# A change to a kernel

A Trainium2 kernel in raw Bass. Each change is traced through the code before it is run; then its result is given, and at the end why.

## The inputs

From the reference program:

~~~python
D_MODEL = 2048
BATCH = 1
SEQ = 256
DEPTH = 2
N_MIXERS = 2
N_HEADS = 16
Q_LORA = 512
KV_LORA = 512
QK_NOPE = 128
QK_ROPE = 64
V_HEAD = 128
QK_HEAD = QK_NOPE + QK_ROPE
ROPE_THETA = 10000.0
Q_BLOCK = 128
POOL_WINDOWS = (2, 4, 8, 16)
N_POOL_GROUPS = len(POOL_WINDOWS)
POOL_GROUP = D_MODEL // N_POOL_GROUPS
D_FF = 4 * D_MODEL
EPS = 1e-6
N_ATTN_LAYERS = (DEPTH + 1) // 2
N_POOL_LAYERS = DEPTH // 2
kernel_name = "hybrid_mla_multiscale_pool_sqrelu"
_drawn_inputs = setup_inputs
def setup_inputs(seed: int = 0) -> dict:
    key = jax.random.key(seed)
    ks = jax.random.split(key, 16)
    f32 = jnp.float32
    def nrm(k, shape, fan_in):
        return jax.random.normal(k, shape, f32) * (fan_in ** -0.5)
    def gain(k, shape):
        return 1.0 + 0.05 * jax.random.normal(k, shape, f32)
    na, nb, nl = N_ATTN_LAYERS, N_POOL_LAYERS, DEPTH
    return {
        "x": jax.random.normal(ks[0], (BATCH, SEQ, D_MODEL), f32),
        "positions": jnp.broadcast_to(jnp.arange(SEQ, dtype=jnp.int32), (BATCH, SEQ)),
        "ln_mix": gain(ks[1], (nl, D_MODEL)),
        "ln_mlp": gain(ks[2], (nl, D_MODEL)),
        "w_dqkv": nrm(ks[3], (na, D_MODEL, Q_LORA + KV_LORA + QK_ROPE), D_MODEL),
        "q_norm": gain(ks[4], (na, Q_LORA)),
        "kv_norm": gain(ks[5], (na, KV_LORA)),
        "w_uq": nrm(ks[6], (na, Q_LORA, N_HEADS * QK_HEAD), Q_LORA),
        "w_ukv": nrm(ks[7], (na, KV_LORA, N_HEADS * (QK_NOPE + V_HEAD)), KV_LORA),
        "w_o": nrm(ks[8], (na, N_HEADS * V_HEAD, D_MODEL), N_HEADS * V_HEAD),
        "w_pool": nrm(ks[9], (nb, N_POOL_GROUPS, POOL_GROUP, POOL_GROUP), POOL_GROUP),
        "pool_scale": gain(ks[10], (nb, D_MODEL)),
        "w_up": nrm(ks[11], (nl, D_MODEL, D_FF), D_MODEL),
        "w_down": nrm(ks[12], (nl, D_FF, D_MODEL), D_FF),
        "final_norm": gain(ks[13], (D_MODEL,)),
    }
def setup_inputs(seed=0):
    import zlib
    import numpy as np
    out = dict(_drawn_inputs(seed))
    spreads = {}
    factors = {'q_norm': 5.788, 'kv_norm': 3.883, 'pool_scale': 5.312}
    for name, (base, spread) in spreads.items():
        noise = np.random.default_rng([zlib.crc32(name.encode()), seed]).standard_normal(out[name].shape)
        drawn = base * np.exp(spread * noise) if base else spread * noise
        out[name] = __import__('jax').numpy.asarray(drawn.astype(out[name].dtype))
    for name, factor in factors.items():
        out[name] = (out[name] * factor).astype(out[name].dtype)
    return out
~~~

## The kernel

This version passes the check below. Parts that the changes do not touch are left out, as marked.

~~~python
import math
from contextlib import ExitStack
import numpy as np
import concourse.bass as bass
from concourse import mybir
F32 = mybir.dt.float32
F32R = mybir.dt.float32r
I32 = mybir.dt.int32
ALU = mybir.AluOpType
ACT = mybir.ActivationFunctionType
P = 128
D_MODEL = 2048
SEQ = 256
NT = SEQ // P
KT = D_MODEL // P
N_HEADS = 16
LORA = 512
LT = LORA // P
NOPE = 128
ROPE = 64
HALF = ROPE // 2
QK_HEAD = NOPE + ROPE
V_HEAD = 128
GH = 4
GROUPS = N_HEADS // GH
# ... lines 26 to 34 left out
SLABS = D_MODEL // COLS
FF_SLABS = D_FF // COLS
FB = COLS // P
U_DQKV = 0
U_ATT = U_DQKV + 2 * KT // 2
U_WO = U_ATT + 8 * GROUPS
U_MLP = (U_WO + SLABS * KT // 2, 0)
# ... lines 42 to 52 left out
GAIN_COL = (0, 2 * KT, KT, 3 * KT)
Q_GAIN = 4 * KT
N_GAINS = 4 * KT + 2 * LT
# ... lines 56 to 61 left out
def trunk(nc, x, positions, ln_mix, ln_mlp, w_dqkv, q_norm, kv_norm, w_uq, w_ukv, w_o,
          w_pool, pool_scale, w_up, w_down, final_norm, shape_consts, band_consts, out):
    ctx = ExitStack()
    with ctx:
        def sb(name, shape, dt=F32):
            return ctx.enter_context(nc.sbuf_tensor(name, shape, dt))
        def sem(name):
            return ctx.enter_context(nc.semaphore(name))
        resid = sb("resid", [P, NT, D_MODEL])
# ... lines 71 to 73 left out
        xt = sb("xt", [P, KT, 2 * SEQ], F32R)
        xt2 = sb("xt2", [P, KT, 2 * SEQ], F32R)
        mid = sb("mid", [P, 2, FB, 2 * SEQ], F32R)
        scratch = sb("scratch", [P, 2 * D_MODEL])
# ... lines 78 to 82 left out
        consts = sb("consts", [P, 3 * P + 1])
        gain_col = sb("gain_col", [P, N_GAINS])
        small = sb("small", [P, 96])
        ps = ctx.enter_context(nc.psum_tensor("ps", [P, 8, COLS], F32))
        ident = consts[:, 0:P]
        causal = consts[:, P:3 * P]
        inv_freq = consts[:, 3 * P:3 * P + 1]
        latent_t = mid[:, :, :, :].rearrange("p a b c -> p (a b) c")
        q_t = xt2[:, 0:4, :]
        k_t = xt2[:, 4:8, :]
        v_hi = xt2[:, 8:10, :]
        v_lo = xt2[:, 10:12, :]
        qr_t = xt2[:, 12:14, :]
        kr_t = xt2[:, 14:16, :]
        turned_into = (xt, xt2, xt, xt2)
        latent = scratch[:, 0:2 * NT * LORA].rearrange("p (t n) -> p t n", t=NT)
        tail_raw = early[:, 0:KT * ROPE].rearrange("p (k c) -> p k c", k=KT)
        tail_hi = q_t[:, 0:2, :].rearrange("p a (k c) -> p (a k) c", c=ROPE)
        tail_lo = q_t[:, 2:4, :].rearrange("p a (k c) -> p (a k) c", c=ROPE)
        k_rope = early[:, KT * ROPE:KT * ROPE + 512].rearrange("p (t a r j) -> p t a r j", t=NT, a=2, r=4)
        pos_i = early[:, 8 * P:8 * P + SEQ].bitcast(I32)
        gain_rows = early[0:N_GAINS, 11 * P:12 * P]
# ... lines 105 to 107 left out
        fold_s = [scratch[:, s * 1024:(s + 1) * 1024].rearrange("p (b n) -> p b n", b=FB) for s in (2, 3)]
        rot_b = scratch[:, 1024:1536].rearrange("p (a n) -> p a n", a=2)
        rot_x = scratch[:, 1536:2048].rearrange("p (a n) -> p a n", a=2)
        rot_c = scratch[:, 3072:3584].rearrange("p (a n) -> p a n", a=2)
        rot_s = scratch[:, 3584:4096].rearrange("p (a n) -> p a n", a=2)
        squares_out = scratch[:, 1024:2048].rearrange("p (t n) -> p t n", t=NT)
        pool_gained = scratch[:, 0:1024].rearrange("p (t n) -> p t n", t=NT)
        pool_sums = [scratch[:, s * 1024:(s + 1) * 1024].rearrange("p (t n) -> p t n", t=NT) for s in (2, 3)]
        result = scratch[:, :].rearrange("p (t n) -> p t n", t=NT)
        sumsq = small[:, 0:8].rearrange("p (t s) -> p t s", t=NT)
# ... lines 118 to 132 left out
        consts_in, gains_in, pos_in, tail_in = sem("consts_in"), sem("gains_in"), sem("pos_in"), sem("tail_in")
# ... lines 134 to 136 left out
        gains_turned, gains_ready, eps_set = sem("gains_turned"), sem("gains_ready"), sem("eps_set")
# ... lines 138 to 147 left out
        c_scaled, c_turned, ct_hi_made, ct_made = sem("c_scaled"), sem("c_turned"), sem("ct_hi_made"), sem("ct_made")
        kr_copied, kr_turned = sem("kr_copied"), sem("kr_turned")
        table_step, angles_made, tables_made = sem("table_step"), sem("angles_made"), sem("tables_made")
        rot_low, rot_step, rot_made, rot_hi, rotated = (sem("rot_low"), sem("rot_step"), sem("rot_made"),
                                                        sem("rot_hi"), sem("rotated"))
        r_summed = sem("r_summed")
        q_low, q_summed, q_hi, q_made = sem("q_low"), sem("q_summed"), sem("q_hi"), sem("q_made")
        k_low, k_summed, k_hi, k_made = sem("k_low"), sem("k_summed"), sem("k_hi"), sem("k_made")
# ... lines 156 to 159 left out
        o_done, o_low, o_summed, o_hi, o_made = (sem("o_done"), sem("o_low"), sem("o_summed"),
# ... lines 161 to 163 left out
        @block.sync
        def _(sp):
            def load(c, source, dyn=0, width=COLS):
                if c >= RAW_SLOTS:
                    sp.wait_ge(lo_made, 2 * (c - RAW_SLOTS) + 2 + dyn)
# ... lines 169 to 180 stand in the diff
                         .rearrange("(k p) n -> p k n", p=P)).then_inc(tail_in, 16)
            uq = rows(w_uq[0], 0).rearrange("p k (h c) -> p k h c", h=N_HEADS)
            ukv = rows(w_ukv[0], 0).rearrange("p k (h c) -> p k h c", h=N_HEADS)
            def load_heads(c, w, h0, c0, width, dyn, h_dyn):
                if c >= RAW_SLOTS:
                    sp.wait_ge(lo_made, 2 * (c - RAW_SLOTS) + 2 + dyn)
                for k in range(LT):
                    dst = weight_raw[:, c % RAW_SLOTS, k, 0:GH * width].rearrange("p (h c) -> p h c", h=GH)
                    sp.dma_start(dst, w[:, k, bass.ds(h_dyn + h0, GH), c0:c0 + width]).then_inc(
# ... lines 190 to 195 left out
            with sp.Fori(0, GROUPS) as g:
                load_group(U_ATT // 2, g * 8, g * GH)
            for slab in range(SLABS):
                for c in range(4):
                    load(U_WO // 2 + 4 * slab + c, rows(w_o[0], 4 * P * c)[:, :, slab * COLS:(slab + 1) * COLS])
# ... lines 201 to 208 left out
            def load_mlp(layer):
                c = U_MLP[layer] // 2
                load_up(layer, c, 0)
                with sp.Fori(0, FF_SLABS // 2 - 1) as i:
# ... lines 213 to 221 left out
            for g in range(SLABS):
                load(U_POOL // 2 + g, rows(w_pool[0, g], 0))
            load_mlp(1)
            for half in range(2):
                cols = slice(half * D_MODEL // 2, (half + 1) * D_MODEL // 2)
                for t, made in enumerate((final_t0, final_t1)):
                    sp.wait_ge(made, half + 1)
                    sp.dma_start(out[0, t * P:(t + 1) * P, cols], result[:, t, cols]).then_inc(out_done, 16)
            sp.wait_ge(out_done, 16 * 2 * NT)
        @block.gpsimd
        def _(pool):
            pool.dma_start(pos_i, positions.to_broadcast([P, SEQ])).then_inc(pos_in, 16)
            pool.dma_start(row_gain[:, :], pool_scale.to_broadcast([P, D_MODEL])).then_inc(scale_in, 16)
            pool.wait_ge(probs_turned, GROUPS)
# ... lines 236 to 240 left out
            for s in range(SLABS - 1):
                pool.wait_ge(squared, NT * (4 * SLABS + s + 1))
                for t in range(NT):
# ... lines 244 to 248 left out
        def raw_ready(v):
            c = v // 2
            per = lambda j: 16 * LT if U_ATT // 2 <= j < U_WO // 2 else 16
# ... lines 252 to 256 left out
        def is_rope(v):
            return U_ATT <= v < U_WO and (v - U_ATT) % 8 in (4, 5)
        @block.scalar
        def _(act):
# ... lines 261 to 272 left out
            def position(k, dyn=0, raw_dyn=0):
                split(k + LEAD, dyn, raw_dyn)
            def squares(n, s):
# ... lines 276 to 279 left out
                if n + s > 0:
                    act.wait_ge(squared, NT * (SLABS * n + s))
                if n > 0 and s == 0:
                    act.wait_ge(totalled, n)
                for t in range(NT):
# ... lines 285 to 288 left out
                nc.scalar.activation(root, total, ACT.Sqrt, bias=eps, scale=1.0 / D_MODEL).then_inc(rooted, 1)
            def turn_hi(n, s):
                for k in range(4 * s, 4 * s + 4):
                    act.wait_ge(turned, 8 * n + k // 2 + 1)
                    bank = TURN_BANK[n][s] + k // 2 % 2
# ... lines 294 to 300 stand in the diff
                                         scale=rstd[:, t:t + 1], accum_out=c_sumsq[:, j, t:t + 1]).then_inc(c_squared, 1)
                act.wait_ge(c_squared, 2 * j + 2)
                nc.scalar.activation(c_root[:, j, :], c_sumsq[:, j, :], ACT.Sqrt, bias=eps,
                                     scale=1.0 / LORA).then_inc(c_rooted, 1)
                act.wait_ge(c_scale_made, j + 1)
# ... lines 306 to 316 stand in the diff
                nc.scalar.copy(fold_b[side], ps[:, 4 * side:4 * side + 4, SEQ:2 * SEQ]).then_inc(low, 1)
# ... lines 318 to 328 stand in the diff
            for s in range(SLABS):
# ... lines 330 to 336 stand in the diff
            for k in range(U_DQKV + 4, U_ATT):
                position(k)
                if k == 5:
                    act.wait_ge(tail_in, 16)
                    nc.scalar.copy(tail_hi, tail_raw).then_inc(tail_hi_made, 1)
                if k == 6:
                    act.wait_ge(angles_made, 1)
                    for a in range(2):
                        nc.scalar.activation(sin_t[:, a, :], rot_c[:, 0, :], ACT.Sin).then_inc(tables_made, 1)
# ... lines 346 to 353 stand in the diff
                    last = nc.scalar.activation(k_rope[:, t, :, r, :],
# ... lines 355 to 370 stand in the diff
                nc.scalar.copy(v_hi[:, :, :], ps[:, 6:8, :]).then_inc(v_hi_made, 1)
            def exps(g, dyn=0):
                act.wait_ge(neg_max_made, g + 1 + dyn)
                for h in range(GH):
                    for t in range(NT):
                        i = NT * h + t
                        part = probs[:, h, SCORE_COLS[t][0]:SCORE_COLS[t][1]]
                        nc.scalar.activation(part, part, ACT.Exp, bias=neg_max[:, i:i + 1], scale=SCALE,
                                             accum_out=row_sum[:, i:i + 1]).then_inc(exp_made, 1)
            def pt_round(g, dyn=0):
# ... lines 381 to 423 stand in the diff
                    squares(1, (k - U_WO) // 8 - 1)
                    turn_hi(1, (k - U_WO) // 8 - 1)
            def mlp(layer, norm_index):
                s0 = layer * FF_SLABS
                def up(b, s, dyn=0, raw_dyn=0):
                    side = 0 if s == 0 else 1
                    for k in range(8):
                        position(b + k, dyn, raw_dyn)
# ... lines 432 to 436 left out
                def square_hi(s, s_dyn=0):
                    round_hi(s0 + s, s_dyn, up_squared, mid[:, s % 2, :, 0:SEQ], fold_s[1], up_hi)
                def down(b, s_up, dyn=0, raw_dyn=0, s_dyn=0):
                    for k in range(8):
                        position(b + k, dyn, raw_dyn)
# ... lines 442 to 462 left out
            for k in range(U_POOL, U_MLP[1]):
                position(k)
# ... lines 465 to 479 left out
            act.wait_ge(gained, NT * SLABS)
            for half in range(2):
                cols = slice(half * D_MODEL // 2, (half + 1) * D_MODEL // 2)
                nc.scalar.activation(result[:, 0, cols], resid[:, 0, cols], ACT.Copy,
                                     scale=rstd[:, 0:1]).then_inc(final_t0, 1)
        @block.vector
        def _(dve):
            def as_f32(a):
                return a.bitcast(F32)
            def split(v, dyn=0):
# ... lines 490 to 492 left out
                if is_rope(v):
                    for (dst, src), (hi, _) in zip(rope_views(weight_lo, v, raw_of(v)),
                                                   rope_views(weight_hi, v, raw_of(v))):
                        last = nc.vector.tensor_tensor(dst, src, as_f32(hi), ALU.subtract)
                else:
                    last = nc.vector.tensor_tensor(weight_lo[:, v % LEAD, :, :], raw_of(v),
                                                   as_f32(weight_hi[:, v % LEAD, :, :]), ALU.subtract)
                last.then_inc(lo_made, 1)
            def position(k, dyn=0):
                split(k + LEAD, dyn)
            def mean_square(n):
                dve.wait_ge(squared, NT * SLABS * (n + 1))
# ... lines 505 to 516 left out
            def turn_lo(n, s):
                for k in range(4 * s, 4 * s + 4):
                    dve.wait_ge(xt_hi_made, KT * n + k // 2 * 2 + 2)
# ... lines 520 to 525 left out
            def c_norm(j):
                dve.wait_ge(c_rooted, j + 1)
                nc.vector.reciprocal(c_rstd[:, j, :], c_root[:, j, :]).then_inc(c_rstd_made, 1)
                dve.wait_ge(c_rstd_made, j + 1)
                nc.vector.tensor_tensor(c_scale[:, j, :], c_rstd[:, j, :], rstd, ALU.mult).then_inc(c_scale_made, 1)
                for k in range(LT):
                    dve.wait_ge(ct_hi_made, LT * j + k // 2 * 2 + 2)
# ... lines 533 to 539 stand in the diff
                steps = [0]
                def then_wait(instruction):
                    steps[0] += 1
                    instruction.then_inc(table_step, 1)
                    dve.wait_ge(table_step, steps[0])
# ... lines 545 to 547 left out
                dve.wait_ge(consts_in, 16)
# ... lines 549 to 554 left out
                for part in (TWO_PI_B, TWO_PI_C):
                    then_wait(nc.vector.scalar_tensor_tensor(out=r, in0=turns, scalar=-part, in1=r,
                                                             op0=ALU.mult, op1=ALU.add))
                then_wait(nc.vector.tensor_scalar(shifted, r, 0.5 * math.pi, None, ALU.add))
                then_wait(nc.vector.tensor_scalar(wrap, shifted, math.pi, -2.0 * math.pi, ALU.is_gt, ALU.mult))
# ... lines 560 to 565 stand in the diff
                nc.vector.tensor_tensor(rot_x[:, 0, :], rot_c[:, 0, :], rot_s[:, 1, :], ALU.subtract)
                nc.vector.tensor_tensor(rot_x[:, 1, :], rot_c[:, 1, :], rot_s[:, 0, :],
                                        ALU.add).then_inc(rot_made, 1)
                dve.wait_ge(rot_hi, n + 1 + dyn)
                nc.vector.tensor_tensor(dst[:, :, SEQ:2 * SEQ], rot_x, as_f32(dst[:, :, 0:SEQ]),
                                        ALU.subtract).then_inc(rotated, 1)
            def fold_sum(n, dyn, low, summed, side):
                dve.wait_ge(low, n + 1 + dyn)
                nc.vector.tensor_tensor(fold_s[side], ps[:, 4 * side:4 * side + 4, 0:SEQ], fold_b[side],
                                        ALU.add).then_inc(summed, 1)
            def subtract_hi(n, dyn, value, dst, hi, made):
# ... lines 577 to 593 stand in the diff
                                        ALU.subtract).then_inc(v_made, 1)
            def mask_scores(g, dyn=0):
                for h in range(GH):
                    if h % 2 == 0:
                        dve.wait_ge(scores_done, 2 * g + h // 2 + 1 + dyn * 2)
                        nc.vector.memset(step_mark[:, h // 2:h // 2 + 1], 0.0)
                    for t in range(NT):
                        lo, hi = SCORE_COLS[t]
                        i = NT * h + t
                        nc.vector.tensor_tensor_reduce(
                            out=probs[:, h, lo:hi], in0=ps[:, 4 + h, lo:hi], in1=causal[:, (1 - t) * P:2 * P],
                            scale=1.0, scalar=-3.4e38, op0=ALU.add, op1=ALU.max,
                            accum_out=row_max[:, i:i + 1]).then_inc(scores_masked, 1)
                dve.wait_ge(scores_masked, 8 * (g + 1) + dyn * 8)
                nc.vector.tensor_scalar(neg_max, row_max, -SCALE, None, ALU.mult).then_inc(neg_max_made, 1)
            def normalise(g, dyn=0):
                dve.wait_ge(exp_made, 8 * (g + 1) + dyn * 8)
                nc.vector.reciprocal(inv_sum, row_sum).then_inc(inv_made, 1)
                dve.wait_ge(inv_made, g + 1 + dyn)
                for h in range(GH):
                    for t in range(NT):
                        i = NT * h + t
                        part = probs[:, h, SCORE_COLS[t][0]:SCORE_COLS[t][1]]
                        nc.vector.tensor_scalar(part, part, inv_sum[:, i:i + 1], None, ALU.mult).then_inc(probs_made, 1)
            def pt_low(g, dyn=0):
                dve.wait_ge(pt_hi_made, 2 * (g + 1) + dyn * 2)
                nc.vector.tensor_tensor(p_t[:, :, 2 * P:4 * P], ps[:, 0:4, 0:2 * P], as_f32(p_t[:, :, 0:2 * P]),
# ... lines 621 to 650 stand in the diff
                    dve.wait_ge(slab_read, s + s_dyn)
                for t in range(NT):
                    cols = resid[:, t, n * COLS:(n + 1) * COLS]
                    sums = ps[:, bank + 2 * (n % 2) + t, :]
                    if scale is None:
                        last = nc.vector.tensor_tensor(cols, sums, cols, ALU.add)
                    else:
                        last = nc.vector.scalar_tensor_tensor(out=cols, in0=sums, scalar=scale[:, t:t + 1],
# ... lines 659 to 661 left out
            for s in range(SLABS):
                if s == 0:
                    dve.wait_ge(gains_ready, 1)
# ... lines 665 to 668 left out
            for k in range(U_DQKV + 4, U_ATT):
                position(k)
# ... lines 671 to 673 left out
                    dve.wait_ge(tail_hi_made, 1)
                    nc.vector.tensor_tensor(tail_lo, tail_raw, as_f32(tail_hi), ALU.subtract).then_inc(tail_made, 1)
                if k == 7:
                    dve.wait_ge(rstd_made, 1)
                    c_norm(0)
# ... lines 679 to 701 stand in the diff
                add_slab(U_WO + 8 * n + 7, S_WO + n, n, 4)
                if n >= 1:
                    turn_lo(1, n - 1)
            def mlp(layer, norm_index):
                s0 = layer * FF_SLABS
                def up(b, s, dyn=0, s_dyn=0):
                    side = 0 if s == 0 else 1
                    for k in range(8):
                        position(b + k, dyn)
# ... lines 711 to 714 left out
                    nc.vector.tensor_tensor(fold_s[0], ps[:, 4 * side:4 * side + 4, 0:SEQ], fold_b[0],
                                            ALU.add).then_inc(up_summed, 1)
                def square(s, s_dyn=0):
                    dve.wait_ge(up_summed, s0 + s + 1 + s_dyn)
                    nc.vector.scalar_tensor_tensor(out=fold_s[1], in0=fold_s[0], scalar=0.0, in1=fold_s[0],
                                                   op0=ALU.max, op1=ALU.mult).then_inc(up_squared, 1)
                def square_low(s, s_dyn=0):
                    subtract_hi(s0 + s, s_dyn, fold_s[1], mid[:, s % 2, :, :], up_hi, up_made)
                def down(b, s, s_up, dyn=0, s_dyn=0):
                    for k in range(8):
                        position(b + k, dyn)
# ... lines 726 to 747 left out
            def add_pooled(g):
# ... lines 749 to 751 left out
                for t in range(NT):
                    nc.vector.tensor_tensor(pool_gained[:, t, :], ps[:, 4 + 2 * (g % 2) + t, :],
                                            row_gain[:, g * COLS:(g + 1) * COLS], ALU.mult).then_inc(pool_scaled, 1)
                dve.wait_ge(pool_scaled, NT * (g + 1))
# ... lines 756 to 765 left out
            for k in range(U_POOL, U_MLP[1]):
                position(k)
# ... lines 768 to 776 left out
            dve.wait_ge(squared, NT * SLABS * 5)
# ... lines 778 to 780 left out
            for t in range(NT):
# ... lines 782 to 784 left out
            dve.wait_ge(gained, NT * SLABS)
# ... lines 786 to 790 left out
        def _(pe):
            mm = nc.tensor.matmul
            def token_unit(k, source, tile, bank, first, last, dyn=0):
                pe.wait_ge(lo_made, k + 1 + dyn)
                s = k % LEAD
                for j in range(2):
                    for t in range(NT):
# ... lines 798 to 800 left out
                        mm(o, hi, weight_hi[:, s, j, :], start=first and j == 0, stop=False)
                        mm(o, hi, weight_lo[:, s, j, :], start=False, stop=False)
                        end = mm(o, lo, weight_hi[:, s, j, :], start=False, stop=last and j == 1)
                end.then_inc(unit_used, 1)
            def weight_unit(k, source, tile, bank, first, last, dyn=0, blocks=FB):
                pe.wait_ge(lo_made, k + 1 + dyn)
                s = k % LEAD
                for j in range(2):
                    for f in range(blocks):
                        w_hi = weight_hi[:, s, j, f * P:(f + 1) * P]
                        w_lo = weight_lo[:, s, j, f * P:(f + 1) * P]
                        both = (w_hi, source[:, tile + j, :], ps[:, bank + f, :])
                        high = (w_lo, source[:, tile + j, 0:SEQ], ps[:, bank + f, 0:SEQ])
                        order = (high, both) if j == 1 else (both, high)
                        for i, (w, m, o) in enumerate(order):
                            end = mm(o, w, m, start=first and j == 0 and i == 0, stop=last and j == 1 and i == 1)
                end.then_inc(unit_used, 1)
            def turn(n, s):
                if n == 0:
                    pe.wait_ge(x_in[s], 16)
                else:
                    pe.wait_ge(slab_read, ADDED_BEFORE[n] + s + 1)
                if s == 2:
                    xt_ready(n, 3)
                if n == 2 and s == 3:
                    xt_ready(n, 7)
                for b in range(2):
                    for a in range(2):
                        f = s * COLS + (2 * b + a) * P
                        for t in range(NT):
                            end = nc.tensor.transpose(
                                ps[:, TURN_BANK[n][s] + b, a * SEQ + t * P:a * SEQ + (t + 1) * P],
                                resid[:, t, f:f + P], ident)
                    end.then_inc(turned, 1)
            def xt_ready(n, k):
                pe.wait_ge(xt_made, KT * n + k + 1)
            def c_turn(j):
                pe.wait_ge(c_scaled, NT * (j + 1))
                for b in range(2):
# ... lines 840 to 863 stand in the diff
                    hi, lo = xt[:, k, t * P:(t + 1) * P], xt[:, k, SEQ + t * P:SEQ + (t + 1) * P]
                    o = ps[:, 4 + t, 0:ROPE]
                    mm(o, hi, tail_hi[:, k, :], start=k == 0, stop=False)
# ... lines 867 to 883 stand in the diff
                    weight_unit(b + u, latent_t, LT + 2 * u, 4, u == 0, u == 1, i * 8)
            def project_rope(g, i=0):
                pe.wait_ge(k_summed, g + 1 + i)
                b = U_ATT + 8 * g + 4
                for u in range(2):
                    weight_unit(b + u, latent_t, 2 * u, 4, u == 0, u == 1, i * 8, blocks=2)
            def project_v(g, i=0):
                b = U_ATT + 8 * g + 6
                for u in range(2):
                    token_unit(b + u, latent_t, LT + 2 * u, 6, u == 0, u == 1, i * 8)
            def scores(g, i=0):
                pe.wait_ge(q_made, g + 1 + i)
                pe.wait_ge(k_made, g + 1 + i)
                pe.wait_ge(rotated, g + 2 + i)
                for h in range(GH):
                    if h == 2:
                        pe.wait_ge(v_made, g + 1 + i)
                    for t in range(NT):
                        lo, hi = SCORE_COLS[t]
                        o, keys = ps[:, 4 + h, lo:hi], (t + 1) * P
                        def three(rows, q, k, start, stop):
                            q_hi, q_lo = q[rows, t * P:(t + 1) * P], q[rows, SEQ + t * P:SEQ + (t + 1) * P]
                            k_hi, k_lo = k[rows, 0:keys], k[rows, SEQ:SEQ + keys]
                            mm(o, q_hi, k_hi, start=start, stop=False)
                            mm(o, q_hi, k_lo, start=False, stop=False)
                            return mm(o, q_lo, k_hi, start=False, stop=stop)
                        three(slice(0, P), q_t[:, h, :], k_t[:, h, :], True, False)
                        rows = slice(h * HALF, (h + 1) * HALF)
                        three(rows, qr_t[:, 0, :], kr_t[:, 0, :], False, False)
                        end = three(rows, qr_t[:, 1, :], kr_t[:, 1, :], False, True)
                    if h % 2 == 1:
                        end.then_inc(scores_done, 1)
            def turn_probs(g, i=0):
                pe.wait_ge(probs_made, 8 * (g + 1) + i * 8)
                pe.wait_ge(q_summed, min(g + 2, GROUPS) + i)
                for h in range(GH):
                    for c in (0, P, 2 * P):
                        end = nc.tensor.transpose(ps[:, h, c:c + P], probs[:, h, c:c + P], ident)
                end.then_inc(probs_turned, 1)
            def values(g, i=0):
                pe.wait_ge(pt_made, 2 * (g + 1) + i * 2)
                pe.wait_ge(v_made, g + 1 + i)
                for h in range(GH):
# ... lines 927 to 931 left out
                    end = mm(halves[:, :, P:2 * P], v_hi[:, 1, c],
                             p_t[:, h, 4 * P:6 * P].rearrange("p (a n) -> p a n", a=2), start=False, stop=True)
                end.then_inc(o_done, 1)
            def attention_step(g, i=0):
                scores(g, i)
                if g > 0:
                    pe.wait_ge(o_summed, g + i)
                project_q(g + 1, i)
                pe.wait_ge(scores_masked, 8 * (g + 1) + i * 8)
                project_k(g + 1, i)
                turn_probs(g, i)
                project_rope(g + 1, i)
# ... lines 944 to 950 stand in the diff
            project_v(0)
            attention_step(0)
            with pe.Fori(0, GROUPS - 2) as i:
                attention_step(1, i)
            scores(GROUPS - 1)
            turn_probs(GROUPS - 1)
            values(GROUPS - 1)
            pe.wait_ge(o_made, GROUPS)
            for n in range(SLABS):
# ... lines 960 to 963 left out
                if n >= 1:
                    turn(1, n - 1)
            def mlp(layer, norm_index):
                s0 = layer * FF_SLABS
                def up(b, s, dyn=0, s_dyn=0):
                    if s >= 2:
                        pe.wait_ge(up_summed, s0 + s + s_dyn)
                    for u in range(8):
                        if s == 0:
                            xt_ready(norm_index, max(2 * u + 1, 11))
                        weight_unit(b + u, xt2, 2 * u, 0 if s == 0 else 4, u == 0, u == 7, dyn)
                        if s == 0 and u == 1:
                            turn(norm_index, SLABS - 1)
                def down(b, s, dyn=0, s_dyn=0, closing=False):
                    pe.wait_ge(up_made, s0 + s + 1 + s_dyn)
                    for n in range(SLABS):
# ... lines 980 to 983 left out
                        if closing and n >= 1:
                            turn(2, n - 1)
# ... lines 986 to 1001 left out
            def pool_products(g):
                xt_ready(2, LT * g + LT - 1)
# ... lines 1004 to 1007 left out
                for u in range(2):
                    token_unit(U_POOL + 2 * g + u, xt, LT * g + 2 * u, 2 * (g % 2), u == 0, u == 1)
            def pool_windows(g):
                pe.wait_ge(pool_copied, g + 1)
                if g == 0:
                    pe.wait_ge(bands_scaled, NT)
                    xt_ready(2, KT - 1)
# ... lines 1015 to 1023 left out
            turn(2, SLABS - 1)
# ... lines 1025 to 1029 left out
            turn(3, 0)
            pool_windows(2)
            pe.wait_ge(pool_copied, 4)
            turn(3, 1)
            pool_windows(3)
            turn(3, 2)
            mlp(1, 3)
_INS = ["x", "positions", "ln_mix", "ln_mlp", "w_dqkv", "q_norm", "kv_norm", "w_uq", "w_ukv", "w_o",
        "w_pool", "pool_scale", "w_up", "w_down", "final_norm"]
def shape_constants():
# ... lines 1040 to 1043 left out
    first = np.concatenate([np.eye(P, dtype=np.float32), causal, np.tile(inv_freq, P // HALF)[:, None]], axis=1)
# ... lines 1045 to 1050 left out
    return np.ascontiguousarray(first), np.ascontiguousarray(second)
def kernel(**inputs):
# ... lines 1053 to 1056 left out
    consts, bands = shape_constants()
    given = [(name, np.ascontiguousarray(inputs[name])) for name in _INS]
    for name, a in given + [("shape_consts", consts), ("band_consts", bands)]:
        arrays[f"in_{name}"] = a
        args.append(nc.dram_tensor(f"in_{name}", a.shape, mybir.dt.from_np(a.dtype), kind="ExternalInput").ap())
# ... lines 1062 to 1065 left out
~~~

## The check

Each version is built for the chip and then run in the instruction-level simulator with its race detector on. The run must end, and the outputs must be finite and agree with the reference within bounds. A version can fail by a data race, a semaphore race, a deadlock, NaN or inf, wrong values, a read of memory that it has not written, or a refusal by the build. The simulator fills memory that was never written with NaN and refuses most reads of bytes that still belong to an earlier tile.

## Change 1, to the kernel above

~~~diff
--- before.py
+++ after.py
@@ -169,12 +169,20 @@
                 sp.dma_start(weight_raw[:, c % RAW_SLOTS, :, 0:width], source).then_inc(raw_in[c % RAW_SLOTS], 16)
             def rows(w, first, n=4):
                 return w[first:first + n * P, :].rearrange("(k p) n -> p k n", p=P)
+            sp.dma_start(consts[:, :], shape_consts).then_inc(consts_in, 16)
             for slab in range(2):
                 for c in range(4):
                     if slab == 0:
                         cols = slice(c * COLS, (c + 1) * COLS)
                         sp.dma_start(resid[:, :, cols], x[0].rearrange("(t p) n -> p t n", p=P)[:, :, cols]
                                      ).then_inc(x_in[c], 16)
+                    if slab == 0 and c == 0:
+                        first = 0
+                        for g in (ln_mix, ln_mlp, q_norm, kv_norm):
+                            n = g.shape[0] * g.shape[1] // P
+                            sp.dma_start(gain_rows[first:first + n, :],
+                                         g.rearrange("l (k p) -> (l k) p", p=P)).then_inc(gains_in, 16)
+                            first += n
                     load(U_DQKV // 2 + 4 * slab + c,
                          rows(w_dqkv[0], 4 * P * c)[:, :, slab * COLS:(slab + 1) * COLS])
             sp.dma_start(tail_raw, w_dqkv[0, :, 2 * LORA:2 * LORA + ROPE]
@@ -294,7 +302,7 @@
                     g = GAIN_COL[n] + k
                     nc.scalar.activation(turned_into[n][:, k, 0:SEQ], ps[:, bank, (k % 2) * SEQ:(k % 2 + 1) * SEQ],
                                          ACT.Copy, scale=gain_col[:, g:g + 1]).then_inc(xt_hi_made, 1)
-            def c_norm(j):
+            def c_norm_start(j):
                 act.wait_ge(unit_used, U_DQKV + 8 * (j + 1))
                 for t in range(NT):
                     nc.scalar.activation(latent[:, t, j * LORA:(j + 1) * LORA], ps[:, 4 + 2 * j + t, :], ACT.Square,
@@ -306,11 +314,12 @@
                 for t in range(NT):
                     nc.scalar.activation(latent[:, t, j * LORA:(j + 1) * LORA], ps[:, 4 + 2 * j + t, :], ACT.Copy,
                                          scale=c_scale[:, j, t:t + 1]).then_inc(c_scaled, 1)
+            def c_round(j):
                 for k in range(LT):
                     act.wait_ge(c_turned, 2 * j + k // 2 + 1)
                     g = Q_GAIN + j * LT + k
                     nc.scalar.activation(latent_t[:, j * LT + k, 0:SEQ],
-                                         ps[:, 2 * j + k // 2, (k % 2) * SEQ:(k % 2 + 1) * SEQ], ACT.Copy,
+                                         ps[:, 6 * j + k // 2, (k % 2) * SEQ:(k % 2 + 1) * SEQ], ACT.Copy,
                                          scale=gain_col[:, g:g + 1]).then_inc(ct_hi_made, 1)
             def fold_low(k, dyn, low, side):
                 act.wait_ge(unit_used, k + 1 + dyn)
@@ -318,11 +327,6 @@
             def round_hi(n, dyn, value_made, dst, value, hi):
                 act.wait_ge(value_made, n + 1 + dyn)
                 nc.scalar.copy(dst, value).then_inc(hi, 1)
-            act.dma_start(consts[:, :], shape_consts).then_inc(consts_in, 16)
-            for n, (g, rows) in enumerate(((ln_mix, 2 * KT), (ln_mlp, 2 * KT), (q_norm, LT), (kv_norm, LT))):
-                first = (0, 2 * KT, 4 * KT, 4 * KT + LT)[n]
-                act.dma_start(gain_rows[first:first + rows, :],
-                              g.rearrange("l (k p) -> (l k) p", p=P)).then_inc(gains_in, 16)
             act.wait_ge(gains_turned, 1)
             nc.scalar.copy(gain_col[:, :], ps[:, 7, 0:N_GAINS]).then_inc(gains_ready, 1)
             act.wait_ge(gains_ready, 1)
@@ -330,7 +334,6 @@
                 turn_hi(0, s)
                 split(2 * s)
                 split(2 * s + 1)
-            for s in range(SLABS):
                 squares(0, s)
             act.wait_ge(eps_set, 1)
             root_of_mean(0, 0)
@@ -346,8 +349,9 @@
                         nc.scalar.activation(cos_t[:, a, :], rot_c[:, 1, :], ACT.Sin).then_inc(tables_made, 1)
                 if k == 7:
                     act.wait_ge(rstd_made, 1)
-                    c_norm(0)
-            c_norm(1)
+                    c_norm_start(0)
+                    c_round(0)
+            c_norm_start(1)
             act.wait_ge(tail_done, 1)
             for t in range(NT):
                 for r in range(4):
@@ -355,16 +359,20 @@
                                                 ps[:, 4 + t, 0:ROPE].rearrange("p (a j) -> p a j", a=2),
                                                 ACT.Copy, scale=rstd[:, t:t + 1])
             last.then_inc(kr_copied, 1)
+            c_round(1)
             round_hi(0, 0, rot_made, kr_t[:, :, 0:SEQ], rot_x, rot_hi)
-            def q_fold(g, dyn=0):
+            def q_low_part(g, dyn=0):
                 fold_low(U_ATT + 8 * g + 1, dyn * 8, q_low, 0)
+            def q_round(g, dyn=0):
                 round_hi(g, dyn, q_summed, q_t[:, :, 0:SEQ], fold_s[0], q_hi)
-            def k_fold(g, dyn=0):
+            def k_low_part(g, dyn=0):
                 fold_low(U_ATT + 8 * g + 3, dyn * 8, k_low, 1)
+            def k_round(g, dyn=0):
                 round_hi(g, dyn, k_summed, k_t[:, :, 0:SEQ], fold_s[1], k_hi)
-            def r_fold(g, dyn=0):
+            def r_low_part(g, dyn=0):
                 act.wait_ge(unit_used, U_ATT + 8 * g + 6 + dyn * 8)
                 nc.scalar.copy(rot_b, ps[:, 4:6, SEQ:2 * SEQ]).then_inc(rot_low, 1)
+            def r_round(g, dyn=0):
                 round_hi(g + 1, dyn, rot_made, qr_t[:, :, 0:SEQ], rot_x, rot_hi)
             def v_round(g, dyn=0):
                 act.wait_ge(unit_used, U_ATT + 8 * g + 8 + dyn * 8)
@@ -381,43 +389,45 @@
                 act.wait_ge(probs_turned, g + 1 + dyn)
                 nc.scalar.copy(p_t[:, :, 0:2 * P], ps[:, 0:4, 0:2 * P]).then_inc(pt_hi_made, 1)
                 nc.scalar.copy(p_t[:, :, 4 * P:5 * P], ps[:, 0:4, 2 * P:3 * P]).then_inc(pt_hi_made, 1)
-            def o_fold(g, dyn=0):
+            def o_low_part(g, dyn=0):
                 act.wait_ge(o_done, g + 1 + dyn)
                 nc.scalar.copy(fold_b[0], ps[:, 0:4, SEQ:2 * SEQ]).then_inc(o_low, 1)
+            def o_round(g, dyn=0):
                 act.wait_ge(o_summed, g + 1 + dyn)
                 nc.scalar.copy(xt[:, bass.ds(dyn * GH + g * GH, GH), 0:SEQ], fold_s[0]).then_inc(o_hi, 1)
             def attention_step(g, i=0):
                 b, dyn, raw_dyn = U_ATT + 8 * (g + 1), i * 8, i * 16 * LT
-                exps(g, i)
+                if g >= 0:
+                    exps(g, i)
                 position(b, dyn, raw_dyn)
+                q_low_part(g + 1, i)
                 position(b + 1, dyn, raw_dyn)
-                q_fold(g + 1, i)
+                q_round(g + 1, i)
                 position(b + 2, dyn, raw_dyn)
+                k_low_part(g + 1, i)
                 position(b + 3, dyn, raw_dyn)
-                k_fold(g + 1, i)
-                pt_round(g, i)
+                k_round(g + 1, i)
+                if g >= 0:
+                    pt_round(g, i)
                 position(b + 4, dyn, raw_dyn)
+                r_low_part(g + 1, i)
                 position(b + 5, dyn, raw_dyn)
-                r_fold(g + 1, i)
-                o_fold(g, i)
+                r_round(g + 1, i)
+                if g >= 0:
+                    o_low_part(g, i)
                 position(b + 6, dyn, raw_dyn)
+                if g >= 0:
+                    o_round(g, i)
+                v_round(g + 1, i)
                 position(b + 7, dyn, raw_dyn)
-                v_round(g + 1, i)
-            for k in range(U_ATT, U_ATT + 8):
-                position(k)
-                if k == U_ATT + 1:
-                    q_fold(0)
-                if k == U_ATT + 3:
-                    k_fold(0)
-                if k == U_ATT + 5:
-                    r_fold(0)
-            v_round(0)
+            attention_step(-1)
             with act.Fori(0, GROUPS - 2) as i:
                 attention_step(0, i)
             attention_step(GROUPS - 2)
             exps(GROUPS - 1)
             pt_round(GROUPS - 1)
-            o_fold(GROUPS - 1)
+            o_low_part(GROUPS - 1)
+            o_round(GROUPS - 1)
             for k in range(U_WO, U_MLP[0]):
                 position(k)
                 if (k - U_WO) % 8 == 7 and k - U_WO > 7:
@@ -533,7 +543,7 @@
                     g = Q_GAIN + j * LT + k
                     nc.vector.scalar_tensor_tensor(
                         out=latent_t[:, j * LT + k, SEQ:2 * SEQ],
-                        in0=ps[:, 2 * j + k // 2, (k % 2) * SEQ:(k % 2 + 1) * SEQ],
+                        in0=ps[:, 6 * j + k // 2, (k % 2) * SEQ:(k % 2 + 1) * SEQ],
                         scalar=gain_col[:, g:g + 1], in1=as_f32(latent_t[:, j * LT + k, 0:SEQ]),
                         op0=ALU.mult, op1=ALU.subtract).then_inc(ct_made, 1)
             def rope_angles():
@@ -560,6 +570,8 @@
                 then_wait(nc.vector.tensor_tensor(shifted, shifted, wrap, ALU.add))
                 nc.vector.tensor_scalar(rot_c, rot_c, PI_IN, -PI_IN, ALU.min, ALU.max).then_inc(angles_made, 1)
             def rotate(n, source, dst, dyn=0):
+                if n >= 1:
+                    dve.wait_ge(rot_made, n + dyn)
                 nc.vector.tensor_tensor(rot_c, source, cos_t[:, :, :], ALU.mult).then_inc(rot_step, 1)
                 nc.vector.tensor_tensor(rot_s, source, sin_t[:, :, :], ALU.mult).then_inc(rot_step, 1)
                 dve.wait_ge(rot_step, 2 * n + 2 + 2 * dyn)
@@ -577,17 +589,10 @@
                 dve.wait_ge(hi, n + 1 + dyn)
                 nc.vector.tensor_tensor(dst[:, :, SEQ:2 * SEQ], value, as_f32(dst[:, :, 0:SEQ]),
                                         ALU.subtract).then_inc(made, 1)
-            def q_fold(g, dyn=0):
-                fold_sum(g, dyn, q_low, q_summed, 0)
-                subtract_hi(g, dyn, fold_s[0], q_t, q_hi, q_made)
-            def k_fold(g, dyn=0):
-                fold_sum(g, dyn, k_low, k_summed, 1)
-                subtract_hi(g, dyn, fold_s[1], k_t, k_hi, k_made)
-            def r_fold(g, dyn=0):
+            def r_sum(g, dyn=0):
                 dve.wait_ge(rot_low, g + 1 + dyn)
                 nc.vector.tensor_tensor(rot_x, ps[:, 4:6, 0:SEQ], rot_b, ALU.add).then_inc(r_summed, 1)
                 dve.wait_ge(r_summed, g + 1 + dyn)
-                rotate(g + 1, rot_x, qr_t, dyn)
             def v_low(g, dyn=0):
                 dve.wait_ge(v_hi_made, g + 1 + dyn)
                 nc.vector.tensor_tensor(v_lo[:, :, :], ps[:, 6:8, :], as_f32(v_hi[:, :, :]),
@@ -621,30 +626,38 @@
                                         ALU.subtract).then_inc(pt_made, 1)
                 nc.vector.tensor_tensor(p_t[:, :, 5 * P:6 * P], ps[:, 0:4, 2 * P:3 * P],
                                         as_f32(p_t[:, :, 4 * P:5 * P]), ALU.subtract).then_inc(pt_made, 1)
-            def o_fold(g, dyn=0):
-                fold_sum(g, dyn, o_low, o_summed, 0)
+            def o_low_part(g, dyn=0):
                 dve.wait_ge(o_hi, g + 1 + dyn)
                 heads = xt[:, bass.ds(dyn * GH + g * GH, GH), :]
                 nc.vector.tensor_tensor(heads[:, :, SEQ:2 * SEQ], fold_s[0], as_f32(heads[:, :, 0:SEQ]),
                                         ALU.subtract).then_inc(o_made, 1)
             def attention_step(g, i=0):
                 b, dyn = U_ATT + 8 * (g + 1), i * 8
-                mask_scores(g, i)
+                if g >= 0:
+                    mask_scores(g, i)
                 position(b, dyn)
+                fold_sum(g + 1, i, q_low, q_summed, 0)
+                if g >= 0:
+                    normalise(g, i)
                 position(b + 1, dyn)
-                q_fold(g + 1, i)
-                normalise(g, i)
+                subtract_hi(g + 1, i, fold_s[0], q_t, q_hi, q_made)
                 position(b + 2, dyn)
+                fold_sum(g + 1, i, k_low, k_summed, 1)
                 position(b + 3, dyn)
-                k_fold(g + 1, i)
-                pt_low(g, i)
+                subtract_hi(g + 1, i, fold_s[1], k_t, k_hi, k_made)
+                if g >= 0:
+                    pt_low(g, i)
                 position(b + 4, dyn)
+                r_sum(g + 1, i)
                 position(b + 5, dyn)
-                r_fold(g + 1, i)
-                o_fold(g, i)
+                rotate(g + 2, rot_x, qr_t, i)
+                if g >= 0:
+                    fold_sum(g, i, o_low, o_summed, 0)
                 position(b + 6, dyn)
+                if g >= 0:
+                    o_low_part(g, i)
+                v_low(g + 1, i)
                 position(b + 7, dyn)
-                v_low(g + 1, i)
             def add_slab(k, s, n, bank, scale=None, dyn=0, s_dyn=0):
                 dve.wait_ge(unit_used, k + 1 + dyn)
                 if s >= 1:
@@ -679,23 +692,16 @@
             c_norm(1)
             dve.wait_ge(kr_turned, 1)
             dve.wait_ge(tables_made, 4)
-            rotate(0, ps[:, 6, :].rearrange("p (a n) -> p a n", a=2), kr_t)
-            for k in range(U_ATT, U_ATT + 8):
-                position(k)
-                if k == U_ATT + 1:
-                    q_fold(0)
-                if k == U_ATT + 3:
-                    k_fold(0)
-                if k == U_ATT + 5:
-                    r_fold(0)
-            v_low(0)
+            rotate(0, ps[:, 4, :].rearrange("p (a n) -> p a n", a=2), kr_t)
+            attention_step(-1)
             with dve.Fori(0, GROUPS - 2) as i:
                 attention_step(0, i)
             attention_step(GROUPS - 2)
             mask_scores(GROUPS - 1)
             normalise(GROUPS - 1)
             pt_low(GROUPS - 1)
-            o_fold(GROUPS - 1)
+            fold_sum(GROUPS - 1, 0, o_low, o_summed, 0)
+            o_low_part(GROUPS - 1)
             for n in range(SLABS):
                 for k in range(8):
                     position(U_WO + 8 * n + k)
@@ -840,24 +846,27 @@
                     for a in range(2):
                         for t in range(NT):
                             f = j * LORA + (2 * b + a) * P
-                            end = nc.tensor.transpose(ps[:, 2 * j + b, a * SEQ + t * P:a * SEQ + (t + 1) * P],
+                            end = nc.tensor.transpose(ps[:, 6 * j + b, a * SEQ + t * P:a * SEQ + (t + 1) * P],
                                                       latent[:, t, f:f + P], ident)
                     end.then_inc(c_turned, 1)
             pe.wait_ge(consts_in, 16)
+            turn(0, 0)
             pe.wait_ge(gains_in, 64)
             nc.tensor.transpose(ps[:, 7, 0:N_GAINS], gain_rows, ident[0:N_GAINS, 0:N_GAINS]).then_inc(gains_turned, 1)
-            turn(0, 0)
             for slab in range(2):
                 for u in range(8):
                     if slab == 0:
-                        if u % 2 == 0 and u < 6:
-                            if u == 4:
-                                pe.wait_ge(gains_ready, 1)
-                            turn(0, u // 2 + 1)
+                        if u in (0, 1, 3):
+                            turn(0, (u + 3) // 2)
                         xt_ready(0, 2 * u + 1)
                     token_unit(U_DQKV + 8 * slab + u, xt, 2 * u, 4 + 2 * slab, u == 0, u == 7)
                     if slab == 1 and u == 1:
                         c_turn(0)
+            def project_q(g, i=0):
+                b = U_ATT + 8 * g
+                for u in range(2):
+                    weight_unit(b + u, latent_t, 2 * u, 0, u == 0, u == 1, i * 8)
+            pe.wait_ge(c_scaled, NT)
             pe.wait_ge(tail_made, 1)
             for t in range(NT):
                 for k in range(KT):
@@ -867,17 +876,15 @@
                     mm(o, hi, tail_lo[:, k, :], start=False, stop=False)
                     end = mm(o, lo, tail_hi[:, k, :], start=False, stop=k == KT - 1)
             end.then_inc(tail_done, 1)
+            pe.wait_ge(ct_made, LT)
+            project_q(0)
             c_turn(1)
             pe.wait_ge(kr_copied, 1)
             for a in range(2):
                 for t in range(NT):
-                    end = nc.tensor.transpose(ps[:, 6, a * SEQ + t * P:a * SEQ + (t + 1) * P],
+                    end = nc.tensor.transpose(ps[:, 4, a * SEQ + t * P:a * SEQ + (t + 1) * P],
                                               k_rope[:, t, a, :, :].rearrange("p r j -> p (r j)"), ident)
             end.then_inc(kr_turned, 1)
-            def project_q(g, i=0):
-                b = U_ATT + 8 * g
-                for u in range(2):
-                    weight_unit(b + u, latent_t, 2 * u, 0, u == 0, u == 1, i * 8)
             def project_k(g, i=0):
                 b = U_ATT + 8 * g + 2
                 for u in range(2):
@@ -944,7 +951,6 @@
                 values(g, i)
                 project_v(g + 1, i)
             pe.wait_ge(ct_made, 2 * LT)
-            project_q(0)
             pe.wait_ge(rot_step, 2)
             project_k(0)
             project_rope(0)
~~~

### Trace

1. Hunks in diff order.
   - sync: `consts` load moved here; four `gain_rows` loads after the first `resid` slab load (`consts_in`, `gains_in`).
   - act: `c_norm` cut into `c_norm_start` and `c_round`; latent turn bank `2 * j` becomes `6 * j`.
   - act: its own DMAs removed; `squares(0, s)` enters the slab loop.
   - act: `c_round(1)` follows the `k_rope` copies; fold helpers split; the first group becomes `attention_step(-1)`.
   - vector: bank `6 * j`; `rotate` gains a `rot_made` wait; folds split; `normalise` moves up; `rotate(0)` reads bank 4.
   - tensor: `turn(0, 0)` before the gain transpose; turns at u = 0, 1, 3; `gains_ready` wait gone; `project_q(0)` before `c_turn(1)`; key-rope transpose goes to bank 4.

2. Loads. Row counts from `g.shape[0] * g.shape[1] // P` are 32, 32, 4, 4, total 72. `N_GAINS` = 64 + 8 = 72. Four increments of 16 give 64, the value waited for, so only all four landing can meet it. The new `first` and `n` do not shadow the function `rows`. `consts` is waited for by `pe.wait_ge(consts_in, 16)` before `ident` is used, and by the vector side in `rope_angles`.

3. Does dropping `gains_ready` let a turn overwrite bank 7 before act copies it? `TURN_BANK` is left out. `turn(0, 1)` stood before that wait in the old code too. `turn(0, 2)` at u = 1 and `turn(0, 3)` at u = 3 both follow `xt_ready(0, 1)` at u = 0. That needs `xt_made`, hence `xt_hi_made`, and act makes that only after its own `act.wait_ge(gains_ready, 1)`. Closed by that chain.

4. Do the earlier turns reuse a live bank? `turn(0, 2)` carries `xt_ready(n, 3)` itself. `turn(0, 3)` formerly stood behind `xt_ready(0, 7)` from u = 3; now only `xt_ready(0, 5)` precedes it. If its bank were that of slab 1, k = 6, 7 could be overwritten. The table is unseen. The removed `gains_ready` wait stood exactly before `turn(0, 3)`, which points at banks 6 and 7, and the reuse wait for s = 3 is written only for n == 2. Banks 6 and 7 are free until slab 1 begins, after `xt_ready(0, 15)`. No printed line shows a fault; a residue of risk stays.

5. Startup progress. Units 0 and 1 need turn 0; unit 2 needs `xt_made` 6 and `turn(0, 1)` is done; unit 4 needs 10, from `turn(0, 2)` at u = 1; unit 6 needs 14, from `turn(0, 3)` at u = 3. Act at s = 3 waits for `turned` 8, which comes before unit 3 and depends only on units 0 to 2. `position(k)` is `split(k + LEAD)` and starts at 4 after eight splits, so LEAD is 4. Split 7 needs unit 3, which needs no split later than split 3. `squares(0, s)` waits for `squared` 2s, its own earlier work. No cycle.

6. Does the earlier `squares` collide with the angles? `squares_out` is scratch 1024:2048. The vector's `rot_c` and `rot_s` are 3072:4096; the temporaries' definitions are partly left out, but four of width 256 fill exactly that area. Nothing printed overlaps.

7. Bank `6 * j`: j = 1 turns write banks 6 and 7, which hold slab 1's sums. `c_turn(1)` waits for `c_scaled` 4, and both readers of those sums, Square then Copy on act, are finished by then. Act and vector both use 6 and 7, matching the transpose.

8. `project_q(0)` writes banks 0 to 3 and reads `latent_t` tiles 0 to 3. `pe.wait_ge(ct_made, LT)` means vector has finished banks 0, 1 and tiles 0 to 3. Banks 2 and 3 no longer carry a latent turn. It needs `lo_made` 18; splits 16 and 17 are made at positions 12 and 13, before `c_norm(1)`. The next act writes to `latent_t`, in `c_round(1)`, go to tiles 4 to 7. `tail_hi` lies in `q_t`, but `q_round(0)` comes after the tail products. Closed.

9. Order around `c_round(1)`. Act: `c_norm_start(1)`, `tail_done`, `kr_copied`, `c_round(1)`. Tensor: tail, `project_q(0)`, `c_turn(1)`, `kr_copied`. Neither waits for something behind the other's wait. Vector's `c_norm(1)` waits for `ct_hi_made`, then `kr_turned`; no cycle.

10. Bank 4 for the key-rope transpose: it held tail sums at columns 0:64, read before `kr_copied`. `rotate(0)` reads bank 4. `project_k(0)` overwrites banks 4 to 7 after `ct_made` 8 (banks 6, 7) and `rot_step` 2 (both products read from bank 4). Closed.

11. Scratch overlays at start. `rotate(0)` writes `rot_x` 1536:2048 over `latent`; vector has waited for `kr_turned`, issued after `c_turn(1)`, and the Trainium skill on TensorE says matmuls complete in program order. `fold_b` is defined in left-out lines; if it takes scratch 0:2048, act's `q_low_part(0)` follows `c_turned` 4 through `c_round(1)`, and `k_low_part(0)` follows `q_round(0)`, whose `q_summed` comes after `rotate(0)` on the vector's strict FIFO.

12. Steady trip g = 0, i = 0: b = 24. Act `q_low_part(1)` waits for unit_used 26; vector `fold_sum` follows `q_low` 2; act `q_round` follows `q_summed` 2; vector subtracts after `q_hi` 2. `k_low_part(1)` may write over `rot_x`: unit_used 28 comes after `scores(0)`, which waited for `rotated` 2, the previous rotation. `r_low_part` writes `rot_b` after `k_round` has waited for `k_summed`. `rotate(2)` overwrites `fold_s[1]` after vector has waited for `k_hi`. Last trip, g = 2: the counts are the same plus 2.

13. `rotate` waits for `rot_made` n + dyn: n = 1 needs 1, made by `rotate(0)`; `rotate(2, ..., i)` needs 2 + i, one per earlier call; `attention_step(2)` calls n = 4 and needs 4. Exact, so no hang. `attention_step(-1)` calls `rotate(1)`, as the old `r_fold(0)` did, and its g < 0 parts are guarded.

14. Could the interleaving lock? `normalise(g)` waits for `exp_made`; act issues `exps(g)` first. `turn_probs` needs `probs_made` and `q_summed` g + 2, both reached before vector's k sum. `pt_round` follows `k_round`. `v_round(g + 1)` before `position(b + 7)` needs units b + 6 and b + 7, whose splits came at positions b + 2 and b + 3. Vector's `position(b + 6)` follows `fold_sum` of o, and act's `o_round` waits for that sum. No cycle.

15. Closing part: final `turn_probs(3)` overwrites banks 0 to 3 after `probs_made` 32, and `normalise(3)` follows the o sum of group 2 on vector. `o_round(3)` writes `xt` tiles 12 to 15 before `o_made` 4. Closed.

16. Weighing: every printed chain closes. The riskiest new access is `project_q(0)` into banks 0 to 3 beside the second latent turn; `6 * j` on all three engines and `pe.wait_ge(ct_made, LT)` close it. The remaining doubt is the earlier `turn(0, 3)` with its bank table out of sight, which would be a race. The forecast is a pass.

Verdict before the run: it passes the check (chance of passing: 83 in 100).

### Result

The version passed the check.

## Why change 1 passed

A near version failed with a data race:

~~~text
RaceCondition: Single-core race (core 0)
READ(scratch) without proper synchronization with prior op WRITE(scratch) which is DVE instruction #82, but this READ is only synchronized with DVE instructions through #80.
Prior Instruction I-2037 : DVE TensorTensor out=[dt.float32@scratch_set+3072:[[4096, 128], [1, 512]]] in=[dt.float32@scratch_set+1536:[[4096, 128], [1, 512]], dt.float32@cos_t_set:[[512, 128], [1, 512]]] op=AluOpType.mult  update:S[rot_step]++1
[cut]
~~~

From that version to this one:

~~~diff
--- before.py
+++ after.py
@@ -422,7 +422,7 @@
                 position(b + 7, dyn, raw_dyn)
             attention_step(-1)
-            attention_step(0)
             with act.Fori(0, GROUPS - 2) as i:
-                attention_step(1, i)
+                attention_step(0, i)
+            attention_step(GROUPS - 2)
             exps(GROUPS - 1)
             pt_round(GROUPS - 1)
@@ -571,4 +571,6 @@
                 nc.vector.tensor_scalar(rot_c, rot_c, PI_IN, -PI_IN, ALU.min, ALU.max).then_inc(angles_made, 1)
             def rotate(n, source, dst, dyn=0):
+                if n >= 1:
+                    dve.wait_ge(rot_made, n + dyn)
                 nc.vector.tensor_tensor(rot_c, source, cos_t[:, :, :], ALU.mult).then_inc(rot_step, 1)
                 nc.vector.tensor_tensor(rot_s, source, sin_t[:, :, :], ALU.mult).then_inc(rot_step, 1)
@@ -649,5 +651,5 @@
                 r_sum(g + 1, i)
                 position(b + 5, dyn)
-                rotate(g + 1, rot_x, qr_t, i)
+                rotate(g + 2, rot_x, qr_t, i)
                 if g >= 0:
                     fold_sum(g, i, o_low, o_summed, 0)
@@ -693,7 +695,7 @@
             rotate(0, ps[:, 4, :].rearrange("p (a n) -> p a n", a=2), kr_t)
             attention_step(-1)
-            attention_step(0)
             with dve.Fori(0, GROUPS - 2) as i:
-                attention_step(1, i)
+                attention_step(0, i)
+            attention_step(GROUPS - 2)
             mask_scores(GROUPS - 1)
             normalise(GROUPS - 1)
~~~

The easiest place to break is the numbering inside `rotate`. Each call adds two to `rot_step`, then `dve.wait_ge(rot_step, 2 * n + 2 + 2 * dyn)` must hold back the reads of `rot_c` and `rot_s`.

`rotate(0)` brings the count to 2. `attention_step(-1)` now calls `rotate(g + 2, rot_x, qr_t, i)`, so n = 1 and the wait asks for 4, its own two products. The first loop trip asks for 6, the second for 8, and `attention_step(GROUPS - 2)` for 10, on the fifth call.

The near version passed `g + 1`. Its second call had n = 0 and waited for 2, which the first call had already met. The message fits: the prior write is the product into scratch+3072, `rot_c`, read from scratch+1536, `rot_x`, so it is not the PSUM-fed first call. The message does not name the reader. It is likely the subtract into `rot_x`, on the same engine.

The deciding rule, that a Vector read after a Vector write needs a wait or an explicit drain, is enforced by the message; the Trainium skill on VectorE says that the DRAIN after every DVE op does not make a same-engine read-after-write safe. The kernel before the change was protected because `r_fold` received the group number and called `rotate(g + 1, rot_x, qr_t, dyn)`. The added `rot_made` wait and the loops, which no longer peel `attention_step(0)` first but run `attention_step(GROUPS - 2)` last, are further differences; none of the differences is run alone.

On a chip. No chip run of this version is shown, and a pass in the simulator leaves that open.

The trace in hindsight. The forecast was right. One remark is false, without effect on the verdict: step 12 says that at g = 2 the counts are the same plus 2, which holds for the per-group counts, while the `unit_used` targets 26 and 28 rise by 16 to 42 and 44. Step 13 came nearest: it numbered the calls n = 0, 1, 2 + i and 4 and found `rot_made` exact, and noted the old `r_fold(0)` called `rotate(1)`. It did not test those numbers against the `rot_step` wait, the one the near version broke; the counts 4, 6, 8 and 10 were left unwritten. Steps 3, 4, 6 and 11 leaned on lines left out: the turn banks, the angle temporaries and `fold_b`. The pass shows that the simulator found no race from the earlier `turn(0, 3)` of step 4. The LEAD of 4 in step 5 was inferred from the position counts.

To carry over. When a helper that waits on a cumulative semaphore is moved to a caller whose group index is shifted, recompute every wait target from the new index, including a Vector engine's wait on its own previous writes.
